# A change to a kernel

A Trainium2 kernel in Tile. Each change is traced through the code before it is run; then its result is given, and at the end why.

## The inputs

From the reference program:

~~~python
D_MODEL = 1024
BATCH = 1
SEQ = 512
DEPTH = 2
N_BRANCH = 4
MIX_W = D_MODEL // N_BRANCH
HEAD_DIM = 64
CONV_A_K = 31
NA_HEADS = MIX_W // HEAD_DIM
NA_ROWS = 8
NA_COLS = 16
GRID_W = 64
DIL_HEADS = MIX_W // HEAD_DIM
DIL_PAIRS = ((128, 1), (512, 4), (2048, 16))
SWA_Q_HEADS = MIX_W // HEAD_DIM
SWA_KV_HEADS = SWA_Q_HEADS // 2
SWA_WINDOW = 128
Q_BLOCK = 128
ROPE_THETA = 500000.0
ROPE_DIMS = HEAD_DIM // 4
D_FF = 2816
FFN_CONV_K = 3
EPS = 1e-6
NEG_INF = -1e30
IN_SIZES = (
    N_BRANCH * D_MODEL,
    2 * MIX_W,
    3 * NA_HEADS * HEAD_DIM,
    3 * DIL_HEADS * HEAD_DIM,
    SWA_Q_HEADS * HEAD_DIM,
    2 * SWA_KV_HEADS * HEAD_DIM,
)
N_IN = sum(IN_SIZES)
IN_SPLITS = [int(s) for s in np.cumsum(IN_SIZES)[:-1]]
kernel_name = 'hybrid_gated_parallel_encoder'
_drawn_inputs = setup_inputs
def setup_inputs(seed: int = 0) -> dict:
    key = jax.random.key(seed)
    ks = jax.random.split(key, 24)
    f32 = jnp.float32
    def nrm(k, shape, scale):
        return jax.random.normal(k, shape, f32) * scale
    def gain(k, shape):
        return 1.0 + 0.02 * jax.random.normal(k, shape, f32)
    return {
        'x': nrm(ks[0], (BATCH, SEQ, D_MODEL), 1.0),
        'g_mix': gain(ks[1], (DEPTH, D_MODEL)),
        'w_in': nrm(ks[2], (DEPTH, D_MODEL, N_IN), D_MODEL ** -0.5),
        'gate_b': nrm(ks[3], (DEPTH, N_BRANCH, D_MODEL), 0.01),
        'a_conv_w': nrm(ks[4], (DEPTH, CONV_A_K, MIX_W), CONV_A_K ** -0.5),
        'a_conv_b': nrm(ks[5], (DEPTH, MIX_W), 0.01),
        'a_ln_g': gain(ks[6], (DEPTH, MIX_W)),
        'a_ln_b': nrm(ks[7], (DEPTH, MIX_W), 0.01),
        'na_qn': gain(ks[8], (DEPTH, HEAD_DIM)),
        'na_kn': gain(ks[9], (DEPTH, HEAD_DIM)),
        'na_rpb': nrm(ks[10], (DEPTH, NA_HEADS, 2 * NA_ROWS - 1, 2 * NA_COLS - 1), 0.1),
        'dil_qn': gain(ks[11], (DEPTH, HEAD_DIM)),
        'dil_kn': gain(ks[12], (DEPTH, HEAD_DIM)),
        'swa_qn': gain(ks[13], (DEPTH, HEAD_DIM)),
        'swa_kn': gain(ks[14], (DEPTH, HEAD_DIM)),
        'swa_sink': nrm(ks[15], (DEPTH, SWA_Q_HEADS), 1.0),
        'w_branch': nrm(ks[16], (DEPTH, N_BRANCH, MIX_W, D_MODEL), MIX_W ** -0.5),
        'w_out': nrm(ks[17], (DEPTH, D_MODEL, D_MODEL), D_MODEL ** -0.5),
        'g_ffn': gain(ks[18], (DEPTH, D_MODEL)),
        'w_up': nrm(ks[19], (DEPTH, D_MODEL, 2 * D_FF), D_MODEL ** -0.5),
        'ffn_conv_w': nrm(ks[20], (DEPTH, FFN_CONV_K, 2 * D_FF), FFN_CONV_K ** -0.5),
        'ffn_conv_b': nrm(ks[21], (DEPTH, 2 * D_FF), 0.01),
        'w_down': nrm(ks[22], (DEPTH, D_FF, D_MODEL), D_FF ** -0.5),
    }
def setup_inputs(seed=0):
    import zlib
    import numpy as np
    out = dict(_drawn_inputs(seed))
    spreads = {}
    factors = {'g_mix': 4.214,
     'gate_b': 8.0,
     'a_conv_b': 5.786,
     'a_ln_g': 4.534,
     'a_ln_b': 8.0,
     'na_qn': 8.0,
     'na_kn': 8.0,
     'na_rpb': 5.194,
     'dil_qn': 8.0,
     'dil_kn': 8.0,
     'swa_qn': 8.0,
     'swa_kn': 8.0,
     'swa_sink': 8.0,
     'g_ffn': 2.801,
     'ffn_conv_b': 5.59}
    for name, (base, spread) in spreads.items():
        noise = np.random.default_rng([zlib.crc32(name.encode()), seed]).standard_normal(out[name].shape)
        drawn = base * np.exp(spread * noise) if base else spread * noise
        out[name] = __import__('jax').numpy.asarray(drawn.astype(out[name].dtype))
    for name, factor in factors.items():
        out[name] = (out[name] * factor).astype(out[name].dtype)
    return out
~~~

## The kernel

This version passes the check below. Parts that the changes do not touch are left out, as marked.

~~~python
from contextlib import ExitStack, nullcontext
from itertools import chain
import numpy as np
import concourse.bass as bass
from concourse import mybir
F32 = mybir.dt.float32
F32R = mybir.dt.float32r
I32 = mybir.dt.int32
AF = mybir.ActivationFunctionType
ALU = mybir.AluOpType
AX = mybir.AxisListType
PSUM = bass.MemoryType.PSUM
P = 128
L = 2
D = 1024
S = 512
KT = D // P
NB = S // P
DFF = 2816
NF = DFF // P
EPS = 1e-6
BIG = 1e30
EB = 4
LAG = 3
_PAR = {}
# ... lines 26 to 30 left out
NPAR = _npar
C_ID, C_ONE, C_DIL, C_SWA, C_COS, C_SIN = 0, 128, 136, 1032, 1416, 1480
NCST = 1544
PHASE = 24
ORDER = (1, 2, 3, 0)
COL_A, COL_NA, COL_DIL, COL_SWA = 4096, 4608, 5376, 6144
def weight_units():
# ... lines 38 to 55 left out
    for m in range(8):
        for k0, kn in ((0, 8), (8, 7), (15, 7)):
            units.append(('down', (m, k0, kn), kn * P))
    return units
UNITS = weight_units()
WLEN = sum(u[2] for u in UNITS) * P
def pack_weights(w_in, w_branch, w_out, w_up, w_down):
    out = np.empty((L, WLEN), np.float32)
    for l in range(L):
        off = 0
        for kind, a, n in UNITS:
            dst = out[l, off:off + n * P]
            off += n * P
            if kind == 'in_t':
                cols, k0, kn = a
                src = np.concatenate([w_in[l][k0 * P:(k0 + kn) * P, c:c + w] for c, w in cols], 1)
                src = src.reshape(kn, P, 512).transpose(1, 0, 2)
            elif kind == 'branch':
# ... lines 74 to 85 left out
    def put(l, name, arr):
        out[l, :, _PAR[name]:_PAR[name] + arr.shape[1]] = arr
# ... lines 88 to 97 left out
        cols, rope = [], []
# ... lines 99 to 108 left out
def na_tables(rpb):
    c_of = np.arange(S) // 8
    r_of = np.arange(S) % 8
    parts = []
    pad = np.concatenate([rpb.reshape(L, 4, -1), np.full((L, 4, 1), -BIG, np.float32)], -1)
    for blk, k0, k1 in ((1, 0, 384), (0, 0, 256), (3, 256, 512)):
        q = blk * P + np.arange(P)
        k = np.arange(k0, k1)
        cq, rq, ck, rk = c_of[q][:, None], r_of[q][:, None], c_of[k][None], r_of[k][None]
        cs = np.clip(cq - 8, 0, 48)
        ok = (ck >= cs) & (ck < cs + 16)
        idx = np.where(ok, (rk - rq + 7) * 31 + np.where(ok, ck - cq + 15, 0), 15 * 31)
        parts.append(pad[:, :, idx])
    return np.ascontiguousarray(np.concatenate(parts, -1), np.float32)
def constants():
    c = np.zeros((P, NCST), np.float32)
    c[:, C_ID:C_ID + P] = np.eye(P)
    c[:, C_ONE:C_ONE + 8] = 1.0
    p = np.arange(P)[:, None]
    d = np.arange(896)[None] - p - 384
    cnt = (np.abs(d) <= 64).astype(int) + ((d % 4 == 0) & (np.abs(d) <= 256)) + (d % 16 == 0)
    c[:, C_DIL:C_DIL + 896] = np.where(cnt > 0, np.log(np.maximum(cnt, 1)), -BIG)
    d = np.arange(384)[None] - P - p
    c[:, C_SWA:C_SWA + 384] = np.where(np.abs(d) <= 128, 0.0, -BIG)
    inv = np.power(500000.0, -(np.arange(0, 16, 2) / 16.0)).astype(np.float32)
    ang = (np.arange(S, dtype=np.float32)[:, None] * inv[None]).astype(np.float32).astype(np.float64)
    cos, sin = np.cos(ang), np.sin(ang)
    c[:, C_COS:C_COS + 64] = np.concatenate([cos, cos], 1).reshape(NB, P, 16).transpose(1, 0, 2).reshape(P, 64)
    c[:, C_SIN:C_SIN + 64] = np.concatenate([sin, -sin], 1).reshape(NB, P, 16).transpose(1, 0, 2).reshape(P, 64)
    return c
class Trunk:
    LOOK = 2
    def __init__(self, nc, tc, xT, W, PAR, TB, CST, out):
        self.nc, self.tc = nc, tc
        self.xT, self.W, self.PAR, self.TB, self.CST, self.out = xT, W, PAR, TB, CST, out
    def weights(self, upto, ahead=3000, parts=1):
        nc = self.nc
        while self.w_emitted < min(upto, len(self.w_list)):
            l, off, n = self.w_list[self.w_emitted]
            with self.tc.high_priority(offset=ahead):
                raw = self.wpool.tile([P, 1024], F32, name="w_raw", tag="w_raw", bufs=2)
                hi = self.wpool.tile([P, 1024], F32R, name="w_hi", tag="w_hi", bufs=3)
                lo = self.wpool.tile([P, 1024], F32R, name="w_lo", tag="w_lo", bufs=3)
                src = self.W[l, off:off + n * P].rearrange("(p c) -> p c", p=P)
                for i in range(parts):
                    s = slice(i * n // parts, (i + 1) * n // parts)
                    nc.sync.dma_start(raw[:, s], src[:, s])
                for i in range(parts):
                    s = slice(i * n // parts, (i + 1) * n // parts)
                    nc.scalar.activation(hi[:, s], raw[:, s], AF.Copy)
                    nc.vector.tensor_tensor(lo[:, s], raw[:, s], hi[:, s].bitcast(F32), ALU.subtract)
            self.w_ready.append((hi, lo))
            self.w_emitted += 1
    def unit(self):
        self.weights(self.w_used + self.LOOK)
        self.w_used += 1
        return self.w_ready.pop(0)
    def mm(self):
        return self.psum.tile([P, 512], F32, name="mm", tag="mm", bufs=4)
    def aux(self):
        return self.psum.tile([P, 512], F32, name="aux", tag="aux", bufs=4)
    def prod(self, ps, wh, wl, xh, xl, start, stop):
        mm = self.nc.tensor.matmul
        mm(ps, lhsT=wh, rhs=xh, start=start, stop=False)
        mm(ps, lhsT=wh, rhs=xl, start=False, stop=False)
        self.last_mm = mm(ps, lhsT=wl, rhs=xh, start=False, stop=stop)
    def after_mm(self, ins):
        info = mybir.DependencyInfo(mybir.DependencyClass.NoSync, mybir.DependencyReason.SCHED_ONLY)
        self.tc.add_manual_dep(ins.ins, self.last_mm.ins.name, info, reason="pace")
    def block(self, ps):
        hi, lo = self.unit()
        for k in range(KT):
            s = slice(k * P, (k + 1) * P)
            self.prod(ps, hi[:, s], lo[:, s], self.Xh[k], self.Xl[k], k == 0, k == KT - 1)
            if k == KT // 2 - 1:
                self.tick()
    def rsqrt(self, pool, x, shape, y):
        v = self.nc.vector
        ii = pool.tile(shape, I32, name="rs_i", tag="rs_i", bufs=2)
        q = pool.tile(shape, F32, name="rs_q", tag="rs_q", bufs=2)
        v.tensor_single_scalar(ii, x.bitcast(I32), 1, ALU.logical_shift_right)
        v.tensor_scalar(y.bitcast(I32), ii, -1.0, float(0x5f3759df), ALU.mult, ALU.add)
        for _ in range(3):
            v.scalar_tensor_tensor(q, y, -0.5, y, ALU.mult, ALU.mult)
            v.tensor_tensor(q, q, x, ALU.mult)
            v.scalar_tensor_tensor(y, q, 1.5, y, ALU.add, ALU.mult)
    def par(self, name, i, rows=slice(None)):
        c = _PAR[name] + i
        return self.prm[rows, c:c + 1]
    def start_norm(self, g):
        self.norm_g = g
        self.sqacc = self.norm.tile([P, S + PHASE], F32, name="sqacc", tag="RB", bufs=1)[:, :S]
        self.Xh, self.Xl = [], []
    def norm_tile(self, d, xn, pool):
        nc = self.nc
        g = self.par(self.norm_g, d)
        xh = self.xpool.tile([P, S], F32R, name=f"xh{d}", tag=f"xh{d}", bufs=1)
        xl = self.xpool.tile([P, S], F32R, name=f"xl{d}", tag=f"xl{d}", bufs=1)
        nc.scalar.activation(xh, xn, AF.Copy, scale=g)
        nc.vector.scalar_tensor_tensor(xl, xn, g, xh.bitcast(F32), ALU.mult, ALU.subtract)
        self.Xh.append(xh)
        self.Xl.append(xl)
        if d == 0:
            nc.scalar.activation(self.sqacc, xn, AF.Square)
        else:
            sq = pool.tile([P, S], F32, name="sq", tag="sq", bufs=2)
            nc.scalar.activation(sq, xn, AF.Square)
            nc.vector.tensor_tensor(self.sqacc, self.sqacc, sq, ALU.add)
    def finish_norm(self, delay):
        nc = self.nc
        sqacc = self.sqacc
        self.rstd = self.norm.tile([P, NB], F32, name="rstd", tag="rstd", bufs=2)
        rstd = self.rstd
        def work():
            for _ in range(delay):
                yield
            ps = self.aux()
            for b in range(NB):
                nc.tensor.matmul(ps[:, b:b + 1], lhsT=sqacc[:, b * P:(b + 1) * P],
                                 rhs=self.cst[:, C_ONE:C_ONE + 1], start=True, stop=True)
            v = self.norm.tile([P, NB], F32, name="ms", tag="ms", bufs=2)
            nc.vector.tensor_scalar(v, ps[:, 0:NB], 1.0 / D, EPS, ALU.mult, ALU.add)
            self.rsqrt(self.norm, v, [P, NB], rstd)
            dg = self.scratch()
            for b in range(NB):
                nc.vector.tensor_scalar(dg[:, b * P:(b + 1) * P], self.ident, 0.0, rstd[:, b:b + 1], ALU.mult, ALU.add)
            yield
            ps = self.aux()
            for b in range(NB):
                t = slice(b * P, (b + 1) * P)
                nc.tensor.matmul(ps[:, t], lhsT=dg[:, t], rhs=self.ident, start=True, stop=True)
            self.RB = self.norm.tile([P, S + PHASE], F32, name="RB", tag="RB", bufs=1)[:, :S]
            nc.scalar.activation(self.RB, ps, AF.Copy)
            yield
        g = work()
        self.loose.append(g)
        self.side.append(g)
    def glu(self):
        nc = self.nc
        for j in range(2):
            u = self.gp.tile([P, 542], F32, name="cv", tag="cv", bufs=4)
            nc.gpsimd.memset(u[:, 0:15], 0.0)
            nc.gpsimd.memset(u[:, 527:542], 0.0)
            ps = self.mm()
            self.block(ps)
            t = self.gp.tile([P, S], F32, name="t1", tag="t1", bufs=2)
            nc.vector.tensor_tensor(t, ps, self.RB, ALU.mult)
            th = self.gp.tile([P, S], F32, name="th", tag="th", bufs=3)
            nc.scalar.activation(th, t, AF.Tanh, scale=0.5)
            self.tick()
            ps = self.mm()
            self.block(ps)
            a = self.gp.tile([P, S], F32, name="t1", tag="t1", bufs=2)
            nc.vector.scalar_tensor_tensor(a, ps, 0.5, self.RB, ALU.mult, ALU.mult)
            nc.vector.scalar_tensor_tensor(u[:, 15:527], th, 1.0, a, ALU.add, ALU.mult)
            self.tick()
            self.glu_u.append(u)
    def conv(self):
# ... lines 267 to 269 left out
        for j in range(2):
            u = self.glu_u[j]
            acc = self.gp.tile([P, 542], F32, name="cv", tag="cv", bufs=4)[:, :S]
            w = lambda t: self.par('a_conv_w', j * 31 + t)
            v.tensor_scalar(acc, u[:, 0:S], w(0), self.par('a_conv_b', j), ALU.mult, ALU.add)
            for t in range(1, 31):
                self.after_mm(v.scalar_tensor_tensor(acc, u[:, t:t + S], w(t), acc, ALU.mult, ALU.add))
                if t % 5 != 2:
                    yield
            accs.append(acc)
        yield
        mv = self.norm.tile([P, NB, 2], F32, name="mv", tag="mv", bufs=1)
        st = self.norm.tile([P, NB, 6], F32, name="bst", tag="bst", bufs=1)
        pss = []
        for h in range(2):
# ... lines 285 to 290 left out
            for b in range(2):
                v.bn_stats(st[:, 2 * h + b, :], ps[:, b * 256:(b + 1) * 256])
                v.bn_aggr(mv[:, 2 * h + b, :], st[:, 2 * h + b, :])
            pss.append(ps)
        ve = self.norm.tile([P, NB], F32, name="ms", tag="ms", bufs=2)
        v.tensor_scalar(ve, mv[:, :, 1], 1.0, EPS, ALU.mult, ALU.add)
        r = self.norm.tile([P, NB], F32, name="rln", tag="rln", bufs=1)
        self.rsqrt(self.norm, ve, [P, NB], r)
        yield
        uns = []
        for h in range(2):
            un = self.gp.tile([P, 542], F32, name="cv", tag="cv", bufs=4)
            for b in range(2):
                tb = 2 * h + b
                v.tensor_scalar(un[:, b * 256:(b + 1) * 256], pss[h][:, b * 256:(b + 1) * 256], mv[:, tb, 0:1],
                                r[:, tb:tb + 1], ALU.subtract, ALU.mult)
            uns.append(un)
        for _ in range(2):
            yield
        yh, yl = self.y_tiles()
        for j in range(2):
            ps = self.aux()
            for tb in range(NB):
                nc.tensor.transpose(out=ps[:, tb * P:(tb + 1) * P],
                                    in_=uns[tb // 2][:, (tb % 2) * 256 + j * P:(tb % 2) * 256 + (j + 1) * P],
                                    identity=self.ident)
            z = self.gp.tile([P, 542], F32, name="cv", tag="cv", bufs=4)
            nc.scalar.activation(z[:, :S], ps, AF.Identity, scale=self.par('ln_g', j), bias=self.par('ln_b', j))
            th = self.gp.tile([P, S], F32, name="th", tag="th", bufs=3)
# ... lines 320 to 322 left out
            v.scalar_tensor_tensor(yl[:, j, :], z[:, :S], 0.5, yh[:, j, :].bitcast(F32), ALU.mult, ALU.subtract)
            yield
        self.Y[0] = (yh, yl)
    def y_tiles(self):
        return [self.gp.tile([P, 2, S], F32R, name=n, tag=n, bufs=2) for n in ("yh", "yl")]
    def token_major(self, evac):
        pss = [self.mm() for _ in range(NB)]
        mm = self.nc.tensor.matmul
        for k in range(KT):
            if k % 2 == 0:
                hi, lo = self.unit()
            s = slice((k % 2) * S, (k % 2 + 1) * S)
            for b in range(NB):
                t = slice(b * P, (b + 1) * P)
                mm(pss[b], lhsT=self.Xh[k][:, t], rhs=hi[:, s], start=k == 0, stop=False)
                mm(pss[b], lhsT=self.Xh[k][:, t], rhs=lo[:, s], start=False, stop=False)
                self.last_mm = mm(pss[b], lhsT=self.Xl[k][:, t], rhs=hi[:, s], start=False, stop=k == KT - 1)
                if k == KT - 1:
                    evac(b, pss[b])
            self.tick()
    def qk_stats(self, Q, nq, nk, rope):
        nc = self.nc
        v = nc.vector
        H = nq + nk
        ss = self.ap.tile([P, NB, 8], F32, name="ss", tag="ss", bufs=2)
        for b in range(NB):
            sq = self.ap.tile([P, S], F32, name="sqq", tag="e", bufs=EB)
            nc.scalar.activation(sq[:, :H * 64], Q[b][:, :H * 64], AF.Square)
            v.tensor_reduce(ss[:, b, :H], sq[:, :H * 64].rearrange("p (h e) -> p h e", e=64), AX.X, ALU.add)
        v.tensor_scalar(ss[:, :, :H], ss[:, :, :H], 1.0 / 64, EPS, ALU.mult, ALU.add)
        rn = self.rsqrt8(ss, H)
        Qv = [q[:, :H * 64].rearrange("p (h e) -> p h e", e=64) for q in Q]
        if rope is not None:
            g = nc.gpsimd
            for b in range(NB):
                A = self.ap.tile([P, 8, 16], F32, name="rA", tag="rA", bufs=1)
                B = self.ap.tile([P, 8, 16], F32, name="rB", tag="rB", bufs=1)
                for t, h0, h1 in ((rope, 0, nq), (rope + 1, nq, H)):
                    x = Qv[b][:, h0:h1, 0:16]
                    c = self.rope_c[t][:, b, :].unsqueeze(1).broadcast_to([P, h1 - h0, 16])
                    s = self.rope_s[t][:, b, :].unsqueeze(1).broadcast_to([P, h1 - h0, 16])
                    g.tensor_tensor(A[:, h0:h1], x, c, ALU.mult)
                    g.tensor_tensor(B[:, h0:h1], x, s, ALU.mult)
                g.tensor_tensor(Qv[b][:, :, 0:8], A[:, :H, 0:8], B[:, :H, 8:16], ALU.add)
                g.tensor_tensor(Qv[b][:, :, 8:16], A[:, :H, 8:16], B[:, :H, 0:8], ALU.add)
        for b in range(NB):
            v.tensor_tensor(Qv[b], Qv[b], rn[:, b, :H].unsqueeze(2).broadcast_to([P, H, 64]), ALU.mult)
        return Q, Qv
    def qk_norm(self, Q, Qv, nq, nk, gcol):
        nc = self.nc
        v = nc.vector
        QS, KH, KL = (self.ap.tile([P, 4, S], F32R, name=n, tag=n, bufs=1) for n in ("QS", "KH", "KL"))
        self.qk = (QS, KH, KL)
        halves = (slice(0, 64), slice(64, 128))
        nat = lambda t: t.rearrange("p (r c) -> p c r", r=8) if gcol == 0 else t
        ord_ = lambda t: t.rearrange("p (c r) -> p c r", r=8) if gcol == 0 else t
        def pair(j):
            ps = self.aux()
            for b in range(NB):
                nc.tensor.transpose(out=ps[:, b * P:(b + 1) * P], in_=Q[b][:, j * P:(j + 1) * P],
                                    identity=self.ident)
            return ps
        def split(ps, rows, g, hi, lo):
            src = nat(ps[rows])
            nc.scalar.activation(ord_(hi), src, AF.Copy, scale=g)
            v.scalar_tensor_tensor(ord_(lo), src, g, ord_(hi.bitcast(F32)), ALU.mult, ALU.subtract)
        gq, gk = self.qg[:, gcol:gcol + 1], self.qg[:, gcol + 1:gcol + 2]
        for j in range(nk // 2):
            ps = pair(nq // 2 + j)
            for e, rows in enumerate(halves):
                split(ps, rows, gk[rows], KH[rows, 2 * j + e], KL[rows, 2 * j + e])
        for e, (rows, oth) in enumerate((halves, halves[::-1])):
            for t in (KH.bitcast(F32), KL.bitcast(F32)):
                nc.sync.dma_start(t[oth, e:nk:2], t[rows, e:nk:2])
        yield
        for j in range(nq // 2):
            ps = pair(j)
            for e, (rows, oth) in enumerate((halves, halves[::-1])):
                split(ps, rows, gq[rows], QS[rows, 2 * j + e], QS[oth, 2 * j + e])
        for _ in range(3):
            yield
    def rsqrt8(self, ss, H):
        x = ss[:, :, :H]
        v = self.nc.vector
        y = self.ap.tile([P, NB, 8], F32, name="r8_y", tag="r8_y", bufs=2)
        q = self.ap.tile([P, NB, 8], F32, name="r8_q", tag="r8_q", bufs=1)
        yy, q = y[:, :, :H], q[:, :, :H]
        ii = q.bitcast(I32)
        v.tensor_single_scalar(ii, x.bitcast(I32), 1, ALU.logical_shift_right)
        v.tensor_scalar(yy.bitcast(I32), ii, -1.0, float(0x5f3759df), ALU.mult, ALU.add)
        for _ in range(3):
            v.scalar_tensor_tensor(q, yy, -0.5, yy, ALU.mult, ALU.mult)
            v.tensor_tensor(q, q, x, ALU.mult)
            v.scalar_tensor_tensor(yy, q, 1.5, yy, ALU.add, ALU.mult)
        return y
    def new_Q(self):
        return [self.ap.tile([P, S], F32, name="Q", tag="Q", bufs=4) for _ in range(NB)]
    def new_V(self):
        return self.ap.tile([P, NB, 4, P], F32R, name="V", tag="V", bufs=2)
    def evac_v(self, V, b, ps, nh):
        nc = self.nc
        s = self.rstd[:, b:b + 1]
        src = ps.rearrange("p (h e) -> p h e", e=64)
        nc.scalar.activation(V[:, :nh, 0:64], src, AF.Copy, scale=s)
        nc.vector.scalar_tensor_tensor(V[:, :nh, 64:128], src, s, V[:, :nh, 0:64].bitcast(F32), ALU.mult,
                                       ALU.subtract)
    def evac_q(self, Q, n=S):
        def evac(b, ps):
            self.nc.scalar.activation(Q[b][:, :n], ps[:, :n], AF.Copy, scale=self.rstd[:, b:b + 1])
        return evac
    def project_qk(self, rope):
        Q = self.new_Q()
        self.token_major(self.evac_q(Q))
        return self.qk_stats(Q, 4, 4, rope)
    def project_v(self, Vn, Vd):
        vn = [self.ap.tile([P, 2, 4, P], F32R, name=n, tag=n, bufs=2) for n in ("pth", "ptl")]
        turn = self.dram.tile([S // 8, 8, 4 * P], F32, name="turn", tag="turn", bufs=1)
        def evac(b, ps):
            t = vn[b // 2][:, b % 2]
            self.evac_v(t, b, ps[:, :256], 4)
            for e in range(2):
                self.nc.sync.dma_start(turn[:, 2 * b + e],
                                       t[64 * e:64 * e + 64].bitcast(F32).rearrange("p h x -> p (h x)"))
            self.evac_v(Vd[:, b], b, ps[:, 256:], 4)
        self.token_major(evac)
        self.nc.sync.dma_start(Vn.bitcast(F32).rearrange("p b h x -> p b (h x)"),
                               turn.rearrange("(b c) r x -> (c r) b x", b=NB))
    def project_swa(self, V):
        Q = self.new_Q()
        copy = self.evac_q(Q, 384)
        def evac(b, ps):
            copy(b, ps)
            self.evac_v(V[:, b], b, ps[:, 384:512], 2)
        self.token_major(evac)
        return self.qk_stats(Q, 4, 2, 2)
    def attention(self, l, kind, V, yi):
        nc = self.nc
        v = nc.vector
        QS, KH, KL = self.qk
        yh, yl = self.y_tiles()
        half = lambda e: slice(64 * e, 64 * e + 64)
        blocks = lambda i: (0, 4) if kind == 'dil' else (max(0, i - 1), min(4, i + 2))
        tabs, yfs, pts = {}, {}, {}
        def scores(h, i):
            hk = h // 2 if kind == 'swa' else h
            if kind == 'na' and i == 0:
                tab = self.ap.tile([P, 896], F32, name="tab", tag="tab", bufs=1)
                nc.sync.dma_start(tab, self.TB[l, h])
                tabs[h] = tab
            k0, k1 = blocks(i)
            n = (k1 - k0) * P
            ps = self.aux()
# ... lines 475 to 485 left out
            e = self.ap.tile([P, S], F32, name="e", tag="e", bufs=EB)
            mx = self.ap.tile([P, 1], F32, name="mx", tag="rl", bufs=4)
            nm = self.ap.tile([P, 1], F32, name="nm", tag="nm", bufs=4)
# ... lines 489 to 492 left out
            ls = self.ap.tile([P, 1], F32, name="ls", tag="ls", bufs=4)
            nc.scalar.activation(e[:, :n], e[:, :n], AF.Exp, bias=nm, accum_out=ls)
            if kind == 'swa':
                sk = self.ap.tile([P, 1], F32, name="sk", tag="sk", bufs=4)
                nc.scalar.activation(sk, self.par('sink', h), AF.Exp, bias=nm)
                v.tensor_tensor(ls, ls, sk, ALU.add)
            rl = self.ap.tile([P, 1], F32, name="rl", tag="rl", bufs=4)
# ... lines 500 to 502 left out
        def transposes(h, i, e):
            hf, u = i // 2, i % 2
            if u == 0:
                pts[h, hf] = [self.ap.tile([P, 4, 256], F32R, name=n, tag=n, bufs=2) for n in ("pth", "ptl")]
# ... lines 507 to 519 left out
        def values(h, hf):
# ... lines 521 to 534 left out
            if h % 2 == 0 and hf == 0:
                yfs[h // 2] = self.ap.tile([P, S], F32, name="yf", tag="yf", bufs=1)
            yf = yfs[h // 2]
            tmp = self.ap.tile([64, 256], F32, name="ytmp", tag="ytmp", bufs=1)
# ... lines 539 to 561 left out
    def gates(self, n):
        nc = self.nc
        v = nc.vector
        ths = []
        for d in range(8):
            ps = self.mm()
            self.block(ps)
            t1 = self.gp.tile([P, S], F32, name="t1", tag="t1", bufs=2)
            v.tensor_tensor(t1, ps, self.RB, ALU.mult)
            th = self.gp.tile([P, S], F32, name="th", tag="th", bufs=3)
            nc.scalar.activation(th, t1, AF.Tanh, scale=0.5, bias=self.gbh[:, n * 8 + d:n * 8 + d + 1])
            ths.append(th)
            self.tick()
            if d in (2, 6):
                bu = self.unit()
            if d >= 2:
                self.branch(n, d - 2, bu, ths[d - 2])
        for d in (6, 7):
            self.branch(n, d, bu, ths[d])
    def branch(self, n, d, bu, th):
        nc = self.nc
        v = nc.vector
        while self.Y[n] is None:
            self.tick()
        yh, yl = self.Y[n]
        ps = self.mm()
        for k in range(2):
            s = slice(((d % 4) * 2 + k) * P, ((d % 4) * 2 + k + 1) * P)
            self.prod(ps, bu[0][:, s], bu[1][:, s], yh[:, k, :], yl[:, k, :], k == 0, k == 1)
        if n == ORDER[0]:
            m = self.gp.tile([P, S], F32, name="mx", tag="mx", bufs=8)
# ... lines 593 to 596 left out
        t = self.gp.tile([P, S], F32, name="t1", tag="t1", bufs=2)
        v.scalar_tensor_tensor(t, th, 1.0, ps, ALU.add, ALU.mult)
        (v if n == ORDER[3] and d >= 6 else nc.gpsimd).tensor_tensor(m, m, t, ALU.add)
        if n == ORDER[3]:
            mh = self.op.tile([P, S], F32R, name=f"mh{d}", tag=f"mh{d}", bufs=1)
            ml = self.op.tile([P, S], F32R, name=f"ml{d}", tag=f"ml{d}", bufs=1)
            nc.scalar.activation(mh, m, AF.Copy, scale=0.5)
            v.scalar_tensor_tensor(ml, m, 0.5, mh.bitcast(F32), ALU.mult, ALU.subtract)
            self.MH.append((mh, ml))
    def tick(self):
        for g in list(self.side):
            with self.tc.issue_after(self.last_mm.ins) if g not in self.loose else nullcontext():
                r = next(g, 'end')
            if r == 'end':
                self.side.remove(g)
            if r in ('end', 'free') and g is self.head:
                self.head = None
                self.activate()
        return bool(self.side)
    def activate(self):
        if self.head is None and self.waiting:
            self.head = self.waiting.pop(0)
            self.side.append(self.head)
    def queue(self, g):
        self.waiting.append(g)
        self.activate()
    def finish(self, g):
        while g in self.side or g in self.waiting:
            self.tick()
    def update(self, d, ps, pool, last):
        nc = self.nc
        xr = pool.tile([P, S], F32, name="xr", tag="xr", bufs=2)
        nc.sync.dma_start(xr, self.xres[d])
        xn = pool.tile([P, S], F32, name="xn", tag="xn", bufs=2)
        nc.vector.tensor_tensor(xn, ps, xr, ALU.add)
        if last:
            nc.sync.dma_start(self.out[d], xn)
        else:
            nc.sync.dma_start(self.xnew[d], xn)
            self.norm_tile(d, xn, pool)
    def new_res(self):
        return [self.dram.tile([P, S], F32, name=f"res{d}", tag=f"res{d}", bufs=2) for d in range(KT)]
    def ffn(self):
        nc = self.nc
        v = nc.vector
        U = []
        for i in range(4):
            u = self.fp.tile([P, 514 + (4 * PHASE if i == 3 else 0)], F32, name=f"U{i}", tag=f"U{i}", bufs=1)
            nc.gpsimd.memset(u[:, 0:1], 0.0)
            nc.gpsimd.memset(u[:, 513:514], 0.0)
            U.append(u)
        F = []
        for i in range(NF):
# ... lines 650 to 654 left out
            for s in range(2):
# ... lines 656 to 659 left out
                y = self.fp.tile([P, S], F32, name=f"cy{s}", tag=f"cy{s}", bufs=2)
# ... lines 661 to 665 left out
                if s == 0:
                    th = self.fp.tile([P, S], F32, name="fth", tag="fth", bufs=2)
# ... lines 668 to 671 left out
            fh = self.fp.tile([P, S], F32R, name=f"fh{i}", tag=f"fh{i}", bufs=1)
            fl = self.fp.tile([P, S], F32R, name=f"fl{i}", tag=f"fl{i}", bufs=1)
# ... lines 674 to 677 left out
    def run(self):
        nc, tc = self.nc, self.tc
        with ExitStack() as st:
            pool = lambda name, **k: st.enter_context(tc.tile_pool(name=name, bufs=1, **k))
            self.const = pool("const")
            self.xpool = pool("xparts")
            self.wpool = pool("weights")
            self.norm = pool("norm")
            self.psum = pool("psum", space=PSUM)
# ... lines 687 to 692 left out
                    off += n * P
            self.w_emitted = self.w_used = 0
            self.w_ready = []
            self.side, self.waiting, self.head, self.loose = [], [], None, []
            self.cst = self.const.tile([P, NCST], F32, name="cst", tag="cst", bufs=1)
            self.ident = self.cst[:, C_ID:C_ID + P]
            self.prm = self.const.tile([P, NPAR], F32, name="prm", tag="prm", bufs=1)
            warm = self.const.tile([P, 1], F32, name="warm", tag="warm", bufs=1)
            nc.vector.memset(warm, 0.0)
            nc.scalar.activation(warm, warm, AF.Exp)
            nc.sync.dma_start(self.prm[:, 0:16], self.PAR[0][:, 0:16])
            with tc.tile_pool(name="first", bufs=1, reuse_waits="tile") as first:
                self.start_norm('g_mix')
                for d in range(KT):
                    xn = first.tile([P, S], F32, name="xn", tag="xn", bufs=8)
                    nc.sync.dma_start(xn, self.xT[d])
                    if d == 0:
                        self.weights(1, 0, 2)
                    self.norm_tile(d, xn, first)
                    if d in (1, 3):
                        self.weights(2 + d // 2, 0)
                    if d == 2:
                        nc.sync.dma_start(self.prm[:, 16:], self.PAR[0][:, 16:])
                nc.sync.dma_start(self.cst, self.CST)
                self.finish_norm(2)
            self.xres = [self.xT[d] for d in range(KT)]
            for l in range(L):
                self.layer(l)
    def load_prm(self, l):
        self.prm = self.const.tile([P, NPAR], F32, name="prm", tag="prm", bufs=1)
        self.nc.sync.dma_start(self.prm, self.PAR[l])
    def layer(self, l):
        tc = self.tc
        last = l == L - 1
        self.derive_params()
        self.Y, self.mixed, self.MH, self.glu_u = [None] * 4, [], [], []
        with tc.tile_pool(name="gate", bufs=1, reuse_waits="tile") as self.gp:
            with tc.tile_pool(name="attn", bufs=1, reuse_waits="tile") as self.ap:
                self.scratch = lambda: self.gp.tile([P, S], F32, name="dg", tag="t1", bufs=2)
                late = lambda n: iter([None] * n)
                Q = self.project_qk(None)
                V = self.new_V()
                self.queue(chain(late(3), self.qk_norm(*Q, 4, 4, 0), self.attention(l, 'na', V, 1)))
                Vd = self.new_V()
                self.project_v(V, Vd)
                Q = self.project_qk(0)
                self.queue(chain(self.qk_norm(*Q, 4, 4, 2), self.attention(l, 'dil', Vd, 2)))
                self.glu()
                self.side.append(self.conv())
                V = self.new_V()
                Q = self.project_swa(V)
                self.queue(chain(self.qk_norm(*Q, 4, 2, 4), self.attention(l, 'swa', V, 3)))
                for n in ORDER[:3]:
                    self.gates(n)
                while self.side:
                    self.tick()
            with tc.tile_pool(name="outp", bufs=1, reuse_waits="tile") as self.op:
                self.gates(ORDER[3])
                self.xnew = self.new_res()
                self.start_norm('g_ffn')
                for d in range(KT):
                    ps = self.mm()
                    hi, lo = self.unit()
                    for k in range(KT):
                        s = slice(k * P, (k + 1) * P)
                        self.prod(ps, hi[:, s], lo[:, s], self.MH[k][0], self.MH[k][1], k == 0, k == KT - 1)
                    self.update(d, ps, self.op, False)
                self.xres = self.xnew
                self.finish_norm(0)
        with tc.tile_pool(name="ffn", bufs=1, reuse_waits="tile") as self.fp:
            self.scratch = lambda: self.fp.tile([P, S], F32, name="dg", tag="cy0", bufs=2)
            F = self.ffn()
            if not last:
                self.load_prm(l + 1)
                self.xnew = self.new_res()
                self.start_norm('g_mix')
            for m in range(KT):
                ps = self.mm()
                for k0, kn in ((0, 8), (8, 7), (15, 7)):
                    hi, lo = self.unit()
                    for j in range(kn):
                        k = k0 + j
                        s = slice(j * P, (j + 1) * P)
                        self.prod(ps, hi[:, s], lo[:, s], F[k][0], F[k][1], k == 0, k == NF - 1)
                self.update(m, ps, self.fp, last)
            if not last:
                self.xres = self.xnew
                self.finish_norm(2)
    def derive_params(self):
        nc = self.nc
        gb = self.const.tile([P, 32], F32, name="gbh", tag="gbh", bufs=2)
        o = _PAR['gate_b']
        nc.vector.tensor_scalar(gb, self.prm[:, o:o + 32], 0.5, None, ALU.mult)
        self.gbh = gb
        o = _PAR['qkg']
        qg = self.const.tile([P, 6], F32, name="qg", tag="qg", bufs=2)
        for t in range(6):
            nc.vector.tensor_scalar(qg[:, t:t + 1], self.prm[:, o + t:o + t + 1], 0.125 if t % 2 == 0 else 1.0,
                                    None, ALU.mult)
        self.qg = qg
        o = _PAR['ropeg']
        self.rope_c, self.rope_s = [], []
        for t in range(4):
            g = self.prm[:, o + 16 * t:o + 16 * t + 16].unsqueeze(1).broadcast_to([P, NB, 16])
            for c0, lst, nm in ((C_COS, self.rope_c, 'rc'), (C_SIN, self.rope_s, 'rs')):
                r = self.const.tile([P, NB, 16], F32, name=f"{nm}{t}", tag=f"{nm}{t}", bufs=1)
                nc.vector.tensor_tensor(r, self.cst[:, c0:c0 + 64].rearrange("p (b e) -> p b e", b=NB), g, ALU.mult)
                lst.append(r)
def kernel(**inputs):
    import concourse.bacc as _bacc
    import concourse.tile as _tile
    from concourse.bass_utils import run_bass_kernel_spmd as _run
    i = {k: np.asarray(a) for k, a in inputs.items()}
    arrays = {
        'xT': np.ascontiguousarray(i['x'][0].T.reshape(KT, P, S)),
        'W': pack_weights(i['w_in'], i['w_branch'], i['w_out'], i['w_up'], i['w_down']),
        'PAR': pack_params(i),
        'TB': na_tables(i['na_rpb']),
        'CST': constants(),
    }
    nc = _bacc.Bacc("TRN2", target_bir_lowering=False, num_devices=1)
    args = [nc.dram_tensor(k, a.shape, F32, kind="ExternalInput").ap() for k, a in arrays.items()]
    out = nc.dram_tensor("outT", (KT, P, S), F32, kind="ExternalOutput").ap()
    with _tile.TileContext(nc) as tc:
        Trunk(nc, tc, *args, out).run()
    r = _run(nc, [arrays], core_ids=[0])
    return np.ascontiguousarray(np.asarray(r.results[0]["outT"]).reshape(D, S).T).reshape(1, S, D)
~~~

## The check

Each version is built for the chip and then run in the instruction-level simulator with its race detector on. The run must end, and the outputs must be finite and agree with the reference within bounds. A version can fail by a data race, a semaphore race, a deadlock, NaN or inf, wrong values, a read of memory that it has not written, or a refusal by the build. The simulator fills memory that was never written with NaN and refuses most reads of bytes that still belong to an earlier tile. Tile gives a tile its slot at its first write; tiles of one tag take their slots in the order in which the code first writes them, while other ready work may be reordered; a deadlock over slots is found when the kernel is built. The race detector takes semaphore waits and drains, with what follows from them, as order. Queue order serves between TensorE's matmuls and transposes, except in the row-tile case below; on another engine it does not order a compute instruction's write after an earlier compute instruction's read, whatever the distance. It also counts as data races, when nothing orders them, two engines on one PSUM bank and 32-partition quadrant, reads included; two matmuls from different row tiles of one tiling mode into one bank and quadrant; and two Pool instructions in which different Q7 cores both read or both write the same 16 partitions, the cores being counted from each operand's start partition. A wait on an engine's compute instruction covers its earlier compute instructions. Most reads of SBUF or PSUM bytes last written under another tensor's name are refused, padding included.

## Change 1, to the kernel above

~~~diff
--- before.py
+++ after.py
@@ -1,4 +1,4 @@
-from contextlib import ExitStack, nullcontext
+from contextlib import ExitStack
 from itertools import chain
 import numpy as np
 import concourse.bass as bass
@@ -31,6 +31,7 @@
 NPAR = _npar
 C_ID, C_ONE, C_DIL, C_SWA, C_COS, C_SIN = 0, 128, 136, 1032, 1416, 1480
 NCST = 1544
+WARM = 10
 PHASE = 24
 ORDER = (1, 2, 3, 0)
 COL_A, COL_NA, COL_DIL, COL_SWA = 4096, 4608, 5376, 6144
@@ -141,7 +142,7 @@
     def __init__(self, nc, tc, xT, W, PAR, TB, CST, out):
         self.nc, self.tc = nc, tc
         self.xT, self.W, self.PAR, self.TB, self.CST, self.out = xT, W, PAR, TB, CST, out
-    def weights(self, upto, ahead=3000, parts=1):
+    def weights(self, upto, ahead=3000, parts=1, queue=None):
         nc = self.nc
         while self.w_emitted < min(upto, len(self.w_list)):
             l, off, n = self.w_list[self.w_emitted]
@@ -152,7 +153,7 @@
                 src = self.W[l, off:off + n * P].rearrange("(p c) -> p c", p=P)
                 for i in range(parts):
                     s = slice(i * n // parts, (i + 1) * n // parts)
-                    nc.sync.dma_start(raw[:, s], src[:, s])
+                    (queue or nc.sync).dma_start(raw[:, s], src[:, s])
                 for i in range(parts):
                     s = slice(i * n // parts, (i + 1) * n // parts)
                     nc.scalar.activation(hi[:, s], raw[:, s], AF.Copy)
@@ -233,6 +234,7 @@
             for b in range(NB):
                 nc.vector.tensor_scalar(dg[:, b * P:(b + 1) * P], self.ident, 0.0, rstd[:, b:b + 1], ALU.mult, ALU.add)
             yield
+            yield
             ps = self.aux()
             for b in range(NB):
                 t = slice(b * P, (b + 1) * P)
@@ -240,9 +242,7 @@
             self.RB = self.norm.tile([P, S + PHASE], F32, name="RB", tag="RB", bufs=1)[:, :S]
             nc.scalar.activation(self.RB, ps, AF.Copy)
             yield
-        g = work()
-        self.loose.append(g)
-        self.side.append(g)
+        self.side.append(work())
     def glu(self):
         nc = self.nc
         for j in range(2):
@@ -328,18 +328,24 @@
     def token_major(self, evac):
         pss = [self.mm() for _ in range(NB)]
         mm = self.nc.tensor.matmul
-        for k in range(KT):
+        def prods(b, k):
+            t, s = slice(b * P, (b + 1) * P), slice((k % 2) * S, (k % 2 + 1) * S)
+            mm(pss[b], lhsT=self.Xh[k][:, t], rhs=hi[:, s], start=k == 0, stop=False)
+            mm(pss[b], lhsT=self.Xh[k][:, t], rhs=lo[:, s], start=False, stop=False)
+            self.last_mm = mm(pss[b], lhsT=self.Xl[k][:, t], rhs=hi[:, s], start=False, stop=k == KT - 1)
+        for k in range(KT - 2):
             if k % 2 == 0:
                 hi, lo = self.unit()
-            s = slice((k % 2) * S, (k % 2 + 1) * S)
             for b in range(NB):
-                t = slice(b * P, (b + 1) * P)
-                mm(pss[b], lhsT=self.Xh[k][:, t], rhs=hi[:, s], start=k == 0, stop=False)
-                mm(pss[b], lhsT=self.Xh[k][:, t], rhs=lo[:, s], start=False, stop=False)
-                self.last_mm = mm(pss[b], lhsT=self.Xl[k][:, t], rhs=hi[:, s], start=False, stop=k == KT - 1)
-                if k == KT - 1:
-                    evac(b, pss[b])
+                prods(b, k)
             self.tick()
+        hi, lo = self.unit()
+        for b in range(NB):
+            prods(b, KT - 2)
+            prods(b, KT - 1)
+            evac(b, pss[b])
+            if b % 2 == 1:
+                self.tick()
     def qk_stats(self, Q, nq, nk, rope):
         nc = self.nc
         v = nc.vector
@@ -387,19 +393,22 @@
             nc.scalar.activation(ord_(hi), src, AF.Copy, scale=g)
             v.scalar_tensor_tensor(ord_(lo), src, g, ord_(hi.bitcast(F32)), ALU.mult, ALU.subtract)
         gq, gk = self.qg[:, gcol:gcol + 1], self.qg[:, gcol + 1:gcol + 2]
+        steps = [[] for _ in range(4)]
         for j in range(nk // 2):
-            ps = pair(nq // 2 + j)
-            for e, rows in enumerate(halves):
-                split(ps, rows, gk[rows], KH[rows, 2 * j + e], KL[rows, 2 * j + e])
-        for e, (rows, oth) in enumerate((halves, halves[::-1])):
-            for t in (KH.bitcast(F32), KL.bitcast(F32)):
-                nc.sync.dma_start(t[oth, e:nk:2], t[rows, e:nk:2])
-        yield
+            steps[0 if gcol == 0 else j].append(('k', j))
         for j in range(nq // 2):
-            ps = pair(j)
-            for e, (rows, oth) in enumerate((halves, halves[::-1])):
-                split(ps, rows, gq[rows], QS[rows, 2 * j + e], QS[oth, 2 * j + e])
-        for _ in range(3):
+            steps[1 if gcol == 0 else nk // 2 + j].append(('q', j))
+        for todo in steps:
+            for what, j in todo:
+                ps = pair(j if what == 'q' else nq // 2 + j)
+                for e, (rows, oth) in enumerate((halves, halves[::-1])):
+                    h = 2 * j + e
+                    if what == 'q':
+                        split(ps, rows, gq[rows], QS[rows, h], QS[oth, h])
+                        continue
+                    split(ps, rows, gk[rows], KH[rows, h], KL[rows, h])
+                    for t in (KH.bitcast(F32), KL.bitcast(F32)):
+                        nc.sync.dma_start(t[oth, h], t[rows, h])
             yield
     def rsqrt8(self, ss, H):
         x = ss[:, :, :H]
@@ -605,7 +614,7 @@
             self.MH.append((mh, ml))
     def tick(self):
         for g in list(self.side):
-            with self.tc.issue_after(self.last_mm.ins) if g not in self.loose else nullcontext():
+            with self.tc.issue_after(self.last_mm.ins):
                 r = next(g, 'end')
             if r == 'end':
                 self.side.remove(g)
@@ -693,7 +702,7 @@
                     off += n * P
             self.w_emitted = self.w_used = 0
             self.w_ready = []
-            self.side, self.waiting, self.head, self.loose = [], [], None, []
+            self.side, self.waiting, self.head = [], [], None
             self.cst = self.const.tile([P, NCST], F32, name="cst", tag="cst", bufs=1)
             self.ident = self.cst[:, C_ID:C_ID + P]
             self.prm = self.const.tile([P, NPAR], F32, name="prm", tag="prm", bufs=1)
@@ -702,19 +711,24 @@
             nc.scalar.activation(warm, warm, AF.Exp)
             nc.sync.dma_start(self.prm[:, 0:16], self.PAR[0][:, 0:16])
             with tc.tile_pool(name="first", bufs=1, reuse_waits="tile") as first:
+                z = first.tile([P, S], F32R, name="zero", tag="zero", bufs=1)
+                nc.gpsimd.memset(z.bitcast(F32), 0.0)
+                ps = self.aux()
+                for i in range(WARM):
+                    nc.tensor.matmul(ps, lhsT=z[:, :P], rhs=z, start=True, stop=True)
                 self.start_norm('g_mix')
                 for d in range(KT):
                     xn = first.tile([P, S], F32, name="xn", tag="xn", bufs=8)
                     nc.sync.dma_start(xn, self.xT[d])
                     if d == 0:
-                        self.weights(1, 0, 2)
+                        self.weights(1, 0, 2, nc.scalar)
                     self.norm_tile(d, xn, first)
                     if d in (1, 3):
                         self.weights(2 + d // 2, 0)
                     if d == 2:
                         nc.sync.dma_start(self.prm[:, 16:], self.PAR[0][:, 16:])
                 nc.sync.dma_start(self.cst, self.CST)
-                self.finish_norm(2)
+                self.finish_norm(6)
             self.xres = [self.xT[d] for d in range(KT)]
             for l in range(L):
                 self.layer(l)
@@ -750,13 +764,20 @@
                 self.gates(ORDER[3])
                 self.xnew = self.new_res()
                 self.start_norm('g_ffn')
-                for d in range(KT):
-                    ps = self.mm()
-                    hi, lo = self.unit()
-                    for k in range(KT):
-                        s = slice(k * P, (k + 1) * P)
-                        self.prod(ps, hi[:, s], lo[:, s], self.MH[k][0], self.MH[k][1], k == 0, k == KT - 1)
-                    self.update(d, ps, self.op, False)
+                for d in range(0, KT, 2):
+                    cuts = (0, KT - 2, KT) if d == 0 else (0, KT)
+                    pss, ws = [self.mm(), self.mm()], []
+                    for k0, k1 in zip(cuts, cuts[1:]):
+                        for e in range(2):
+                            if k0 == 0:
+                                ws.append(self.unit())
+                            hi, lo = ws[e]
+                            for k in range(k0, k1):
+                                s = slice(k * P, (k + 1) * P)
+                                self.prod(pss[e], hi[:, s], lo[:, s], self.MH[k][0], self.MH[k][1], k == 0,
+                                          k == KT - 1)
+                            if k1 == KT:
+                                self.update(d + e, pss[e], self.op, False)
                 self.xres = self.xnew
                 self.finish_norm(0)
         with tc.tile_pool(name="ffn", bufs=1, reuse_waits="tile") as self.fp:
@@ -777,7 +798,7 @@
                 self.update(m, ps, self.fp, last)
             if not last:
                 self.xres = self.xnew
-                self.finish_norm(2)
+                self.finish_norm(0)
     def derive_params(self):
         nc = self.nc
         gb = self.const.tile([P, 32], F32, name="gbh", tag="gbh", bufs=2)
~~~

### Trace

1. The diff, hunk by hunk.
   - `nullcontext` import dropped and `WARM = 10` added.
   - `weights` gains `queue`, so a `w_raw` load may issue from ScalarE.
   - `finish_norm` gets a second `yield` before the `RB` matmuls. The `loose` list goes.
   - `token_major`: k = 0..5 loop as before, with one tick each. The last unit then runs per block b: two `prods`, `evac`, and a tick after b = 1 and b = 3.
   - `qk_norm`: four steps; K halves copied by one DMA per head and part; tiles `QS`, `KH`, `KL`.
   - `tick`: always under `issue_after`. `run` drops `loose`.
   - `run`: tile `zero`, ten matmuls into an `aux` bank, first weights on `nc.scalar`, `finish_norm(6)`.
   - `layer`: the `w_out` loop goes in pairs with `cuts`; the last `finish_norm` has delay 0.

2. `weights`: `(queue or nc.sync).dma_start(raw[:, s], src[:, s])` with `nc.scalar`, a plain F32 copy from DRAM to SBUF. The Trainium skill's DMA page puts plain loads on SP or ACT alike. Tile tracks the tile `raw`, so both activations wait for their halves. Closed.

3. Warm-up. `z` is F32R [128, 512], filled through `z.bitcast(F32)` by a Pool memset into SBUF, before the matmuls that read it under the same tile. Each matmul is [128, 128] by [128, 512] into `ps`, 512 fp32 words, which is one bank, with `start=True`. Nothing reads `ps`, and its next holder is a later `aux` tile that waits for release. `zero` adds 2 KiB per partition in the small `first` pool. No fault appears there.

4. `tick` under `issue_after(self.last_mm.ins)`. Is `last_mm` set at the first tick? `token_major` assigns it in `prods` for k = 0 before its `self.tick()`. `warm` matmuls do not tick. Closed.

5. Closure of `prods`: `hi` and `lo` are assigned in `token_major` and read as free names at call time. At k = 0, 2, 4 a unit is taken; after the loop one more. That is four units, as k = 0, 2, 4, 6 before. `s` for KT - 2 = 6 is 0:512 and for 7 is 512:1024. Start falls at k = 0 and stop at k = 7 for each bank `pss[b]`. Each bank holds a single accumulation group, so interleaving across banks does no harm. Closed.

6. Ticks against `finish_norm(6)` in layer 0. The generator begins `for _ in range(delay): yield`. With delay 6 the first six `next` calls each return from that loop, and the seventh goes on to `ps = self.aux()`, the `sqacc` matmuls, `ms`, and `self.rsqrt(self.norm, v, [P, NB], rstd)`, the first write of `rstd`.
   Which ticks come before it is needed? After `finish_norm(6)` comes `self.layer(0)`, then `derive_params`, which has no tick, then `self.project_qk(None)`, whose `new_Q` has none. `token_major`: k = 0 gives next 1, k = 3 gives next 4, k = 5 gives next 6. No other call ticks: `unit` calls `weights`, which does not.
   Then b = 0: `prods(0, 6)`, `prods(0, 7)`, `evac(0, pss[0])`. The `evac` is `evac_q`: `activation(Q[b][:, :n], ps[:, :n], AF.Copy, scale=self.rstd[:, b:b + 1])`. `self.rstd` is already the tile object made in `finish_norm`, so Python raises nothing. b = 1 evacuates the same way. Only then does `if b % 2 == 1: self.tick()` give next 7, which writes `rstd`.

7. Could something else have written those bytes under that name? `rstd` comes from `self.norm.tile(..., tag="rstd", bufs=2)`. The first `finish_norm` of the run is this one, and the only writer is `self.rsqrt(..., rstd)` inside `work`. The two evacuations of layer 0 therefore precede every write in the traced program. Tile takes dependencies in traced order, so the later `rsqrt` is at most ordered after the reads, never before. Nothing repairs it by reordering. In the old code the delay was 2, so next 3 at k = 2 wrote `rstd` and `evac` at k = 7 came afterwards.
   The scale operand of the activations for b = 0 and b = 1 is a [128, 1] column of a tile without a written byte, and a tile gets its slot only at its first write. Either the read is refused as unwritten or it would return NaN fill.

8. The other `finish_norm` calls. For layer 1 the delay is 0, so next 1 at k = 0 writes `rstd`, and next 3 writes `RB`. `glu` and `gates` follow many ticks later. Before `ffn`, `finish_norm(0)` now needs three nexts for `RB` instead of two. `block` ticks once each; the remaining ticks and the first `RB` read of `ffn` are in lines left out, so nothing is concluded from them.

9. `qk_norm` steps. For 'na' (gcol 0, nk 4, nq 4): step 0 holds both K pairs, step 1 both Q pairs, steps 2 and 3 are empty: four yields. For 'dil': k0, k1, q0, q1. For 'swa' (nk 2, nq 4): k0, q0, q1, empty. The old code yielded once plus three, also four, so `attention` starts after the same count. The heads: K pair j writes rows e of h = 2j + e, and the DMA copies `t[rows, h]` to `t[oth, h]`; for nk 4 the heads 0..3 cover what `e:nk:2` covered. Both halves are written before use, and the copies follow their `split` by tile tracking. Closed.

10. Pairs in the `w_out` loop. At d = 0 the cuts are (0, 6) and (6, 8): bank A k 0..5, bank B k 0..5, A k 6, 7, update, B k 6, 7, update. Two `mm` banks of four are open. Weights: `unit` for u emits up to u + 1, for u + 1 up to u + 2, so three units live against `bufs=3` for `w_hi` and `w_lo`. The next pair's first unit emits u + 3 into the slot of u, whose readers were traced already. `MH` has eight entries. No cycle appears.

11. Weighing. The space, slot and bank checks close. The read of `rstd` in `evac` for b = 0 and 1 of the very first projection precedes its only write on every schedule, and it sits near the start of the program, ahead of anything the unseen `ffn` lines could add. The forecast is a read of memory never written, perhaps refused already while building.

Verdict before the run: it reads memory that it has not written, or goes out of bounds (chance of passing: 4 in 100).

### Result

The version read memory that it had not written, or went out of bounds.

~~~text
RuntimeError: Attempt to read data for sbuf tensor rstd_188 (id: 51) accessed memory that's uninitialized
~~~

## Trying a fix

Steps 6 and 7 hold: `rstd_188` is the `rstd` tile of `finish_norm(6)`, read by `evac` for b = 0 before next 7 writes it. The repair must bring that write within the six loop ticks; a delay of 5 is the largest that does.

~~~diff
--- before.py
+++ after.py
@@ -729,5 +729,5 @@
                         nc.sync.dma_start(self.prm[:, 16:], self.PAR[0][:, 16:])
                 nc.sync.dma_start(self.cst, self.CST)
-                self.finish_norm(6)
+                self.finish_norm(5)
             self.xres = [self.xT[d] for d in range(KT)]
             for l in range(L):
~~~

With delay 5, next 6 falls in the tick of k = 5 and writes all of `rstd` before the first `evac`. Next 7 only yields and next 8, after b = 3, writes `RB`, well before `glu`. Layer 1 starts with delay 0 and is safe. The main risk is the feed-forward part: `RB` now takes three ticks after `finish_norm(0)`, and the lines that first read it are left out. Chance of passing: 73 in 100.

The patched version passed the check.

The pass confirms that writing `rstd` one tick earlier, in the tick of k = 5, removes the read of unwritten memory; the patched version was not run on a chip. It cures the fault and gives up one tick of the longer delay. Another place to mend is `token_major`: with the four `evac` calls after the b loop, delay 6 would also write first. So the try's "must bring that write within the six loop ticks" holds only while `token_major` stays as it is. The `ffn` risk did not come about; the extra `yield` was not tested alone.

## Why change 1 failed

The deciding rule is that the bytes of a tile must be written, in the order in which the code is traced, before most reads of them, an activation's scale operand among these; making the tile object writes no bytes. The rule comes from the message and the check, the order from the code. Before the change, delay 2 put the write at k = 2, five k steps ahead of the first `evac`.

A chip would meet the fault too: it would scale the first two blocks of Q by whatever bytes lay there, and `qk_stats` could cancel only a positive scale, neither so small that `EPS` counts nor so large that the squares overflow.

The trace in hindsight. Steps 6 and 7 decided it: the count of six nexts before the b loop, the seventh after the evacuation of b = 1, and `rsqrt` as the only writer recount correctly. The result settles their either-or: the read was refused as uninitialized, when the program ran, so the hedge in step 11 about a refusal while building did not come about. Step 8 left the first `RB` read of `ffn` open because those lines are left out; the failing run does not settle it. The patched version keeps `finish_norm(0)` and the extra `yield` there, and it passes.

To carry over. When a generator's delay is raised or the ticks of a loop are moved, count the `next` calls up to its first write and compare them with the first traced read. Do so for each call that makes the tile anew: what was written to an earlier tile of the same tag does not count for it.
